# A change to a kernel

A Trainium2 kernel in raw Bass. Each change is traced through the code before it is run; then its result is given, and at the end why.

## The inputs

From the reference program:

~~~python
D_MODEL = 2048
BATCH = 1
SEQ = 256
DEPTH = 1
DILATED_GROUPS = ((128, 1), (512, 4), (2048, 16))
N_ATTN_GROUPS = len(DILATED_GROUPS)
HEADS_PER_GROUP = 4
HEAD_DIM = 128
N_ATTN_HEADS = N_ATTN_GROUPS * HEADS_PER_GROUP
QKV_W = N_ATTN_HEADS * HEAD_DIM
ATTN_OUT = HEADS_PER_GROUP * HEAD_DIM
REL_BUCKETS = 32
REL_MAX_DIST = 2048
D_INNER = 2 * D_MODEL
SSM_HEAD_DIM = 64
SSM_HEADS = D_INNER // SSM_HEAD_DIM
SSM_GROUPS = 8
HEADS_PER_SSM_GROUP = SSM_HEADS // SSM_GROUPS
D_STATE = 128
CONV_K = 4
CHUNK = 128
CONV_DIM = D_INNER + 2 * SSM_GROUPS * D_STATE
D_FF = ((8 * D_MODEL // 3 + 255) // 256) * 256
SPLITS = (QKV_W, QKV_W, QKV_W, D_INNER, CONV_DIM, SSM_HEADS, D_MODEL, D_MODEL)
N_IN = sum(SPLITS)
EPS = 1e-6
BRANCH_WIDTH = D_MODEL // 2
N_BRANCH = 3
PLE_DIM = 256
NORM_EPS = 1e-6
LRU_BLOCK = 64
LRU_BLOCKS = BRANCH_WIDTH // LRU_BLOCK
CONV_WIDTH = 4
LRU_C = 8.0
NSA_HEADS = BRANCH_WIDTH // HEAD_DIM
NSA_KV_HEADS = 2
CMP_BLOCK = 32
CMP_STRIDE = 16
def setup_inputs(seed=0):
    out = dict(first_inputs(seed))
    for name, value in second_inputs(seed + 1).items():
        if name != "x":
            out[name + "_2"] = value
    return out
def setup_inputs(seed=0):
    import zlib
    import numpy as np
    out = dict(_drawn_inputs(seed))
    spreads = {}
    factors = {'b_mod': 3.621,
     'conv_b': 8.0,
     'd_skip': 4.404,
     'ssm_norm_w': 3.161,
     'conv_b_2': 2.744,
     'lru_ba_2': 52.161,
     'lru_bx_2': 22.084,
     'cmp_pos_2': 8.0,
     'nsa_q_gain_2': 8.0,
     'nsa_k_gain_2': 8.0,
     'fox_q_gain_2': 8.0,
     'fox_k_gain_2': 8.0}
    for name, (base, spread) in spreads.items():
        noise = np.random.default_rng([zlib.crc32(name.encode()), seed]).standard_normal(out[name].shape)
        drawn = base * np.exp(spread * noise) if base else spread * noise
        out[name] = jnp.asarray(drawn.astype(out[name].dtype))
    for name, factor in factors.items():
        out[name] = (out[name] * factor).astype(out[name].dtype)
    return out
~~~

## The kernel

This version passes the check below. Parts that the changes do not touch are left out, as marked.

~~~python
from contextlib import ExitStack
import numpy as np
import concourse.bass as bass
from concourse import mybir
F32 = mybir.dt.float32
F32R = mybir.dt.float32r
ALU = mybir.AluOpType
ACT = mybir.ActivationFunctionType
AX = mybir.AxisListType
P = 128
S = 256
D = 2048
DT = D // P
# ... lines 14 to 28 left out
C0, E0 = {}, {}
_c = _e = 0
for _n, _k, _r in PHASES:
    C0[_n], E0[_n] = _c, _e
# ... lines 33 to 53 left out
def wide(i, n):
    return slice(i * n, i * n + n)
def first_and_second_block(nc, w16, w11, wm, cst_d, onehot, xt, pt, wab, cw2, out):
    ctx = ExitStack()
    with ctx:
        BASE = 16512
        CSTB = BASE + 98304
        W = CSTB + 9216
        def sb(name, shape, offset, dt=F32):
            return nc.alloc_sbuf_tensor_at(name, shape, dt, offset=offset)
        def sem(name):
            return ctx.enter_context(nc.semaphore(name))
# ... lines 66 to 86 left out
        rstd = sb("rstd", [P, S], CSTB + 8192)
        def C(name, a=0, n=1):
            return cst[:, CO[name] + a:CO[name] + a + n]
        def Cd(name, a):
            return cst[:, CO[name] + a:CO[name] + a + 1]
        ident = C("ident", 0, 128)
        xT = sb("xT", [P, DT, S], W)
        sqT = sb("sqT", [P, 4, S], W + 16384)
# ... lines 95 to 101 left out
        macd = [sb(f"macd{n}", [P, 512], W + o) for n, o in enumerate((96256, 102400))]
# ... lines 103 to 109 stand in the diff
        qkv = sb("qkv", [P, 36, S], W)
# ... lines 111 to 145 left out
        xq = sb("xq", [P, DT, S], W)
# ... lines 147 to 154 left out
        root3 = sb("root3", [P, S], W + 12288)
        accM = sb("accM", [P, DT, S], W + 16384)
        yb2 = sb("yb2", [P, 8, 2, S], W + 32768, F32R)
        yb_hi, yb_lo = yb2[:, :, 0, :], yb2[:, :, 1, :]
        R2 = W + 49152
        stat = sb("stat", [P, 6, S], R2)
# ... lines 161 to 169 stand in the diff
        lcon = sb("lcon", [P, 6, 8], CSTB + 7968)
        zf = sb("zf", [P, S], CSTB + 6272)
        gn = sb("gn", [P, 2, 24], CSTB + 7296)
        cn = sb("cn", [P, 2, 8], CSTB + 7488)
# ... lines 174 to 189 left out
        fx = sb("fx", [P, 24, S], R2)
        vn3 = sb("vn3", [P, 2, 8, P], R2 + 24576)
        lg3 = sb("lg3", [P, 2, 4, S], R2 + 32768)
# ... lines 193 to 198 stand in the diff
        x1_d = nc.dram_tensor("x1_d", [P, DT * S], F32, kind="Internal").ap()
        ac_d = nc.dram_tensor("ac_d", [SG, 8 * S], F32, kind="Internal").ap()
        x1f_d = nc.dram_tensor("x1f_d", [P, DT * S], F32, kind="Internal").ap()
        e_d = nc.dram_tensor("e_d", [P, DT * S], F32, kind="Internal").ap()
# ... lines 203 to 208 left out
        used = sem("used")
        evac = sem("evac")
# ... lines 211 to 228 left out
        rq, rm, rv, rs = sem("rms_squares"), sem("rms_sum"), sem("rms_recip"), sem("rms_root")
        acts_ok = sem("acts_ok")
# ... lines 231 to 253 left out
        uc_ok, wab_in, lru_mm, lru_g, lru_l, lru_e, lru_w, lru_q, lru_y = (sem("lru_" + n) for n in (
# ... lines 255 to 257 left out
        zf_ok, gn_mm, gn_ok = sem("zf_ok"), sem("gn_mm"), sem("gn_ok")
        kp_ok, cw2_in, kc_mm, kc_ev = sem("kp_ok"), sem("cw2_in"), sem("kc_mm"), sem("kc_ev")
        hq, hm, hv, hr = sem("head_squares"), sem("head_sum"), sem("head_recip"), sem("head_root")
        hn_ok = sem("head_normed")
# ... lines 262 to 268 stand in the diff
            _p += n
# ... lines 270 to 272 left out
        B2, _b = {}, 0
# ... lines 274 to 289 left out
        for name, _, r in PHASES:
            for i in range(r):
# ... lines 292 to 295 left out
                REGION.append((2, 0) if name in ("sp0", "sp1") and i == 2 else ((e + 1) % 2 if triple and i == 0 else E0[name] % 2 if triple else e % 2, 1 if triple and i == 2 else 0))
# ... lines 297 to 304 stand in the diff
                return pw[:, 2, :]
            return accp[:, bank, :] if WIDE[e] else accp[:, bank, half * S:half * S + S]
        def out_of(n):
            by_dve, count = FREED[n - 1]
            return (summed if by_dve else evac), count
# ... lines 310 to 393 left out
        def _(pe):
            def chunk(c, e, rhs, nk=16, start=True, stop=True, after=None):
                if start:
                    pe.wait_ge(*out_of(after or e - 1))
                pe.wait_ge(lo_done, c + 1)
                for k in range(nk):
                    x2 = rhs(k)
                    wh, wl = whi[:, c % 4, k, :], wlo[:, c % 4, k, :]
                    first, last = start and k == 0, stop and k == nk - 1
                    mm = product(acc_of(e), wh, wl, x2, first, last, WIDE[e])
                    if k == 7 or k == nk - 1:
                        mm.then_inc(used, 1)
# ... lines 406 to 418 left out
            def acts(k):
                return act2[:, k]
            def quarters(s):
# ... lines 422 to 424 left out
                for i in range(4):
                    acc = QACC[4 * g + i]
                    for k in range(4):
                        wh, wl = whi[:, c % 4, 4 * i + k, :], wlo[:, c % 4, 4 * i + k, :]
                        first, last = q == 0 and k == 0 and i % 2 == 0, q == 3 and k == 3
# ... lines 430 to 436 stand in the diff
                    pe.wait_ge(quarter_lo, 4 * n + q + 1)
                    for i in range(3):
# ... lines 439 to 446 left out
                        if q == 3:
                            mm.then_inc(used, 2)
# ... lines 449 to 463 left out
                mm.then_inc(mod_used, 1)
# ... lines 465 to 473 stand in the diff
                        if eh >= 2:
                            pe.wait_ge(*out_of(eh - 1))
                        for m in range(ms):
                            for k in range(kts):
                                kk = 8 * h + (r * ms + m) * kts + k
# ... lines 479 to 485 stand in the diff
            rms_summed(1, S, sqX[:, 0, :])
# ... lines 487 to 491 left out
            mod_block(0)
# ... lines 493 to 523 stand in the diff
            pe.wait_ge(oneh_in, 16)
# ... lines 525 to 663 left out
            def late(rhs, k0, sm, n):
                def f(k):
                    if k == k0:
                        pe.wait_ge(sm, n)
                    return rhs(k)
                return f
# ... lines 670 to 679 left out
            for c in range(4):
                pe.wait_ge(lo_done, C0["ap"] + c + 1)
                for h in range(2):
                    e = E0["ap"] + 2 * c + h
                    pe.wait_ge(*out_of(e - 1))
# ... lines 685 to 689 left out
                    mm.then_inc(used, 1)
            eight("ga", acts)
# ... lines 692 to 701 stand in the diff
                for m in range(2):
# ... lines 703 to 708 left out
            pe.wait_ge(hid_ok, 1)
# ... lines 710 to 723 stand in the diff
                    chunk(c, e, acts)
                    return
                def rhs(k):
                    if n == 2 and ph == "a" and k == 0:
                        pe.wait_ge(acts_ok, 7)
# ... lines 729 to 732 left out
                    return yb2[:, k]
# ... lines 734 to 740 stand in the diff
                pe.wait_ge(wab_in, 16 * (i + 1))
# ... lines 742 to 749 left out
            chunk(C0["bf"], E0["bf"], acts)
            def head_sum(n, cols=512):
# ... lines 752 to 759 stand in the diff
                for n in range(len(srcs) // 2):
                    if n0 + n >= 2:
                        pe.wait_ge(tp_ev, n0 + n - 1)
                    for m in range(2):
                        for t in range(2):
                            mm = pe.transpose(pw[:, 2 + (n0 + n) % 2, (2 * m + t) * P:(2 * m + t + 1) * P],
                                              srcs[2 * n + m][:, t * P:(t + 1) * P], ident)
# ... lines 767 to 776 stand in the diff
            pe.wait_ge(kp_ok, 1)
            for j in range(8):
# ... lines 779 to 781 left out
                if j % 4 == 0:
                    pe.wait_ge(*out_of(e - 1))
                for h in range(2):
                    for k in range(4 * h, 4 * h + 4):
# ... lines 786 to 789 left out
# ... lines 790 to 795 stand in the diff
# ... lines 796 to 872 left out
            for c in range(25):
# ... lines 874 to 877 left out
                if c >= 18 and c % 2 == 0:
                    pe.wait_ge(*out_of(E0["fx"] + c))
# ... lines 880 to 883 left out
            for c in range(8):
                chunk(C0["fg"] + c, E0["fg"] + c, acts)
            for n in range(24):
# ... lines 887 to 893 stand in the diff
        def _(act):
            def hi(c):
                if c >= CHUNKS:
                    return
                act.wait_ge(raw_in[c % 4], c // 4 * 16 + 16)
                if c >= 4:
                    act.wait_ge(used, 2 * (c - 4) + 2)
                k = KFO if C0["fo"] <= c < C0["lx"] else 16
                act.activation(whi[:, c % 4, 0:k, :], raw[:, c % 4, 0:k, :], ACT.Copy).then_inc(hi_done, 1)
            def split_hi(c):
                hi(c + 1)
            def take(c, e, out, func=ACT.Copy, n=S, rows=P, **kw):
                act.wait_ge(used, 2 * (c + SHARED[e]) + 2)
                bank, half = REGION[e]
                act.activation(out, accp[0:rows, bank, half * S:half * S + n], func, **kw).then_inc(evac, 1)
            def root(n, o, v):
                act.wait_ge(rv, n)
                act.activation(o, v, ACT.Sqrt).then_inc(rs, 1)
# ... lines 912 to 914 left out
            act.activation(cact[:, :], C("c", 0, 16), ACT.Silu).then_inc(cact_ok, 1)
            act.wait_ge(x_in, 16)
            act.activation(sqX[:, 8:16, :], xT[:, 8:16, :], ACT.Square).then_inc(e_sq, 1)
            for n in range(2):
                act.activation(nudge[:, n:n + 1], C("c", n, 1), ACT.Copy).then_inc(silu_d, 1)
            act.activation(nudge[:, 2:3], C("c"), ACT.Copy).then_inc(s0_ev, 1)
            def hi_quarter(n, src):
                act.wait_ge(quarter, n + 1)
                t = slice(4 * (n % 4), 4 * (n % 4) + 4)
                act.activation(act_hi[:, t, :], src[:, t, :], ACT.Copy).then_inc(quarter_hi, 1)
            def mod_copy(n):
                act.wait_ge(mod_used, 4 * n + 4)
# ... lines 927 to 959 stand in the diff
                act.wait_ge(used, 2 * (C0["qs"] + 9 + g) + 2)
                for i in range(4 * g, 4 * g + 4):
                    act.activation(qkv[:, i, :], QACC[i], ACT.Copy).then_inc(evac, 1)
# ... lines 963 to 966 left out
            act.wait_ge(e_st, 16)
# ... lines 968 to 972 left out
            act.activation(aneg[0:64, :], C("alog")[0:64, :], ACT.Exp).then_inc(spe, 1)
            act.wait_ge(brow_mm, 1)
            for g in range(3):
                ins = act.activation(brow[:, g, :], pw[0:4, g, :], ACT.Copy)
# ... lines 977 to 1117 left out
            act.wait_ge(acts_ok, 2)
            act.dma_start(x1[:, :, :], xt).then_inc(x_in, 16)
            for j in range(16):
                split_hi(C0["wo"] + j + 1)
            hi(C0["fi"] + 2)
# ... lines 1123 to 1140 stand in the diff
            act.wait_ge(used, 2 * C0["fo"])
            act.wait_ge(x1_st, 16)
            act.dma_start(x1r[:, :, :].rearrange("p k n -> p (k n)"), x1_d).then_inc(x1_in, 16)
            for i in range(0, 8):
                for m in range(2):
                    for q in range(4):
# ... lines 1147 to 1157 stand in the diff
                    act.wait_ge(x1f_st, 16)
                hi_quarter(n, accM)
            def biased(ph, n, dst, func):
# ... lines 1161 to 1172 stand in the diff
                    m = n // 3 * 2 + n % 3
                    if m >= 4:
                        act.wait_ge(*out_of(E0["br" + ph] + (m - 4) // 2 * 4 + 2 + m % 2 + 1))
                    elif m == 0 and ph == "a":
                        act.wait_ge(acts_ok, 7)
                    elif m == 0:
                        act.wait_ge(yb_ok, 8 if ph == "b" else 16)
                    take(C0["br" + ph] + n, E0["br" + ph] + n // 3 * 4 + n % 3, tm2[:, m % 4, :], ACT.Sigmoid,
                         bias=C("b2", B2["mg" + ph] + m))
            def gate_take(ph, t):
                split_hi(C0[ph] + t + 1)
                done = 8 if ph == "fg" else 0
                if t == 0:
                    act.wait_ge(*out_of(E0["brb" if ph == "fg" else "bra"] + 32))
                if t >= 4:
                    act.wait_ge(yb_ok, done + t - 3)
                take(C0[ph] + t, E0[ph] + t, tm2[:, t % 4, :], ACT.Silu, bias=C("b2", B2[ph] + t))
            act.wait_ge(pad_ok, 1)
# ... lines 1191 to 1209 stand in the diff
                            act.dma_start(wabs[:, :, :, :], wab[:, 4:8]).then_inc(wab_in, 16)
                        for t in range(4):
                            act.activation(lr[:, t, :], pw[:, t, 0:S], ACT.Sigmoid, bias=C("ba", 4 * i + t))
# ... lines 1213 to 1219 stand in the diff
            act.activation(sft[32:40, 1, :], sft[32:40, 0, :], ACT.Exp, scale=-1.0).then_inc(spe, 1)
            act.wait_ge(*out_of(E0["bf"] + 1))
            act.activation(zf[0:24, :], zf[0:24, :], ACT.Sigmoid).then_inc(zf_ok, 1)
            def head_squares(n, src):
                if n >= 2:
                    act.wait_ge(hm, n - 1)
                act.activation(hq_[:, n % 2, :], src, ACT.Square).then_inc(hq, 1)
# ... lines 1227 to 1232 left out
            for c in range(20):
                if c:
                    split_hi(C0["nq"] + c + 1)
                if c - 3 in NSA_N:
# ... lines 1237 to 1243 stand in the diff
            act.dma_start(cw2s[:, :, :, :], cw2).then_inc(cw2_in, 16)
# ... lines 1245 to 1250 left out
            act.activation(hc[:, :, :, :].rearrange("p x m n -> p (x m n)"), pw[:, 4, 0:120], ACT.Copy).then_inc(hct_ev, 1)
            branch_take("a", 0)
            def copy_out(n, dst):
                act.wait_ge(tp_mm, n + 1)
                act.activation(dst.rearrange("p t m d -> p m t d"),
                               pw[:, 2 + n % 2, :].rearrange("p (m t d) -> p m t d", m=2, t=2), ACT.Copy).then_inc(tp_ev, 1)
# ... lines 1257 to 1264 left out
            def attention(b0, b1, ph):
                for b in range(b0, b1):
# ... lines 1267 to 1270 left out
                    for r in range(4):
                        kw = {"accum_out": sums[:, b % 2, r:r + 1]} if kind else {}
                        ins = act.activation(l[:, r, 0:n], l[:, r, 0:n], ACT.Exp, bias=nmx[:, b % 2, r:r + 1], **kw)
# ... lines 1274 to 1311 left out
            act.wait_ge(acts_ok, 8)
# ... lines 1313 to 1318 stand in the diff
        @block.vector
        def _(dve):
# ... lines 1321 to 1327 left out
            def split_lo(c):
                lo(c + 1)
            def add(c, e, out):
                dve.wait_ge(used, 2 * c + 2)
# ... lines 1332 to 1342 left out
            def pair(hi, lo, src):
                dve.tensor_copy(hi, src)
                dve.drain()
                return dve.tensor_tensor(lo, src, hi.bitcast(F32), ALU.subtract)
            def rms_root(n, ss, v, width, r=None, sems=None):
                r = rstd[:, :] if r is None else r
                sm, sv, sr, tmp, rec = sems
                dve.wait_ge(sm[0], sm[1])
                dve.tensor_scalar(v, ss, 1.0 / width, EPS, ALU.mult, ALU.add)
                dve.drain()
                dve.reciprocal(rec, v).then_inc(sv, 1)
                dve.wait_ge(sr[0], sr[1])
                newton(r, v, tmp)
# ... lines 1356 to 1440 left out
            def modulate(m, src, gain, norm, sh, sc):
# ... lines 1442 to 1445 left out
                for k in range(4 * m, 4 * m + 4):
                    ins = dve.tensor_scalar(src[:, k, :], src[:, k, :], gain[:, k:k + 1], modT[:, sh + k:sh + k + 1],
# ... lines 1448 to 1461 left out
            dve.drain().then_inc(rq, 1)
            lo(0)
            lo(1)
            rms_root(1, pw[:, 4, 0:S], sqT[:, 1, :], D, sems=((rm, 1), rv, (rs, 1), sqT[:, 2, :], sqT[:, 0, :]))
# ... lines 1466 to 1468 left out
            for q in range(4):
# ... lines 1470 to 1473 left out
                modulate(q, xT, gain1, C("n1", 0, 16), 0, 16)
                low_quarter(q, xT)
# ... lines 1476 to 1498 stand in the diff
                split_lo(c + 1)
# ... lines 1500 to 1503 left out
            dve.wait_ge(used, 2 * C0["dt"] + 2)
            dve.tensor_reduce(dtr[:, :], accp[0:64, 0, :].rearrange("p (a n) -> p n a", a=2), AX.X, ALU.add).then_inc(summed, 1)
# ... lines 1506 to 1508 left out
            dve.wait_ge(*out_of(E0["gs"]))
# ... lines 1510 to 1687 left out
            for j in range(16):
# ... lines 1689 to 1694 left out
                if j:
                    ins = gate_a(j - 1)
            ins.then_inc(mg_ok, 1)
            gate_a(15)
            dve.drain().then_inc(acts_ok, 1)
# ... lines 1700 to 1702 left out
            for j in range(16):
# ... lines 1704 to 1706 left out
                ins = add_scaled(c, e, x1[:, j, :], modT[:, 32 + j:33 + j])
# ... lines 1708 to 1710 left out
                dve.tensor_tensor(ssum[:, 0, :], ssum[:, 0, :], sq1[:, 14, :], ALU.add)
# ... lines 1712 to 1718 stand in the diff
                modulate(m, sq1, gain2, C("n2", 0, 16), 48, 64)
# ... lines 1720 to 1724 left out
            dve.drain().then_inc(acts_ok, 1)
            def hidden(f):
                dve.wait_ge(shaped, SH0["fi"] + f + 1)
# ... lines 1728 to 1734 left out
            for j in range(2 * FF_T):
# ... lines 1736 to 1745 left out
                if j % 2:
                    ins = hidden(j // 2)
# ... lines 1748 to 1768 left out
                    dve.scalar_tensor_tensor(ssum[:, 1:2, :], sqt, fin, ssum[:, 1:2, :], ALU.mult, ALU.add)
# ... lines 1770 to 1776 stand in the diff
            dve.scalar_tensor_tensor(w, v3, EPS, w, ALU.mult, ALU.add)
            dve.drain()
# ... lines 1779 to 1785 stand in the diff
                    ins = dve.scalar_tensor_tensor(accM[:, k, :], x1r[:, k, :], lcon[:, k // 8, k % 8:k % 8 + 1], rstd[:, :], ALU.mult, ALU.mult)
                ins.then_inc(quarter, 1)
            normed(0)
            for m in range(1, 4):
                normed(m)
# ... lines 1791 to 1797 stand in the diff
            for n in range(2):
                ins = dve.memset(ub2[:, n, 0:3], 0.0)
            dve.drain().then_inc(pad_ok, 1)
            def conv2(t):
                u, o = ub2[:, t % 2:t % 2 + 1, :], uc[:, one(t), :]
                dve.tensor_scalar(o, u[:, :, 0:S], Cd("cw2", t * 4), Cd("cb2", t), ALU.mult, ALU.add)
                for k in range(1, 4):
                    dve.drain()
                    ins = dve.scalar_tensor_tensor(o, u[:, :, k:k + S], Cd("cw2", t * 4 + k), o, ALU.mult, ALU.add)
                ins.then_inc(post, 1)
            for j in range(8):
                if j == 1:
                    lo(C0["lx"] + 4)
                if j >= 3:
                    split_lo(C0["lx"] + j + 1)
# ... lines 1813 to 1820 stand in the diff
                dve.drain().then_inc(lru_l, 1)
                split_lo(C0["lg"] + 4 * i + 2)
# ... lines 1823 to 1846 stand in the diff
                split_lo(C0["br" + ph] + n + 1)
                if n % 3 == 2:
                    for h in range(2):
# ... lines 1850 to 1852 left out
                        dve.wait_ge(*out_of(e - 1))
                        dve.wait_ge(used, 2 * (C0["br" + ph] + n) + h + 1)
                        dve.tensor_tensor(o, acc_of(e), tm2[:, m % 4, :], ALU.mult).then_inc(summed, 1)
# ... lines 1856 to 1858 left out
                        if ph == "c":
                            dve.drain()
# ... lines 1861 to 1867 stand in the diff
            dve.tensor_scalar(zf[f, :], zf[f, :], -1.0, None, ALU.mult)
# ... lines 1869 to 1873 left out
            dve.tensor_tensor_scan(zf[f, :], sft[f, 0, :], sft[f, 4, :], 0.0, ALU.mult, ALU.add)
# ... lines 1875 to 1886 stand in the diff
                ins = dve.scalar_tensor_tensor(tiles, tiles, gain, hr_[:, :], ALU.mult, ALU.mult)
# ... lines 1888 to 1899 left out
            for c in range(2, 20):
                split_lo(C0["nq"] + c + 1)
# ... lines 1902 to 1907 stand in the diff
# ... lines 1908 to 1917 left out
            rms_root(None, pw[:, 5, 0:30], kcs[:, 3, :], P, kcs[:, 1, :], sems=((hm, 7), hv, (hr, 7), kcs[:, 4, :], kcs[:, 2, :]))
# ... lines 1919 to 2000 left out
            for n in range(24):
# ... lines 2002 to 2004 left out
                if n % 3 == 2:
                    for k in range(n // 3 * 2, n // 3 * 2 + 2):
                        dve.scalar_tensor_tensor(x2T[:, k, :], x2T[:, k, :], C("fin", k), root3[:, :], ALU.mult, ALU.mult)
            dve.drain().then_inc(acts_ok, 1)
# ... lines 2009 to 2025 stand in the diff
# ... lines 2026 to 2074 left out
    w2 = f("w_in_2")[0]
    b2 = f("b_in_2")[0]
# ... lines 2077 to 2094 left out
    chunks += [tiles(w2[:, o2["lx"]]), tiles(w2[:, o2["lg"]]),
               tiles(gates(w2)), tiles(w2[:, o2["q"]]), tiles(w2[:, o2["kv"]]), hidden, merged(0),
               tiles(w2[:, o2["ng"]]), tiles(w2[:, o2["fx"]]), merged(1),
               tiles(w2[:, o2["fg"]]), merged(2),
               tiles(f("w_out_2")[0]),
               tiles(f("w_ple_gate_2")[0])]
# ... lines 2101 to 2122 left out
    put("b2", per_tile(np.concatenate(order)))
# ... lines 2124 to 2132 left out
    put("pleg", per_tile(f("ple_gain_2")[0]))
# ... lines 2134 to 2162 left out
~~~

## The check

Each version is built for the chip and then run in the instruction-level simulator with its race detector on. The run must end, and the outputs must be finite and agree with the reference within bounds. A version can fail by a data race, a semaphore race, a deadlock, NaN or inf, wrong values, a read of memory that it has not written, or a refusal by the build. The simulator fills memory that was never written with NaN and refuses most reads of bytes that still belong to an earlier tile.

## Change 1, to the kernel above

~~~diff
--- before.py
+++ after.py
@@ -103,7 +103,6 @@
         e0T = sb("e0T", [P, DT, S], W + 73728)
         mraw_x = sb("mraw_x", [P, 2, 4, 512], W + 20480)
         sqX = sb("sqX", [P, DT, S], BASE + 65536)
-        sqE = sb("sqE", [P, DT, S], BASE + 81920)
         p_in = sb("p_in", [P, 2, S], W + 90112)
         p2 = sb("p2", [P, 2, 2, S], W + 92160, F32R)
         p_hi, p_lo = p2[:, :, 0, :], p2[:, :, 1, :]
@@ -161,9 +160,10 @@
         tm2 = sb("tm2", [P, 4, S], W + 98304)
         t3 = sb("t3", [P, 2, S], W + 102400)
         uc = sb("uc", [P, 8, S], R2 + 20480)
-        gl = sb("gl", [P, 4, S], R2 + 28672)
+        gl = sb("gl", [P, 8, S], W + 16384)
         lw = sb("lw", [P, 4, S], R2 + 32768)
-        lr, li, lt = (sb(n, [P, 4, S], W + 4096 * k) for k, n in enumerate(("lr", "li", "lt")))
+        lt = sb("lt", [P, 4, S], W + 8192)
+        LR, LI = ([sb(f"{n}{i}", [P, 4, S], W + o + (24576 if i else 0)) for i in range(2)] for n, o in (("lr", 0), ("li", 4096)))
         la = sb("la", [P, 4, S], W + 98304)
         wabs = sb("wabs", [P, 4, 2, P], R2 + 36864)
         ub2 = sb("ub2", [P, 2, 259], R2 + 40960)
@@ -193,6 +193,7 @@
         pT3 = sb("pT3", [P, 2, 8, P], R2 + 40960)
         m2_2 = sb("m2_2", [P, DT, 2, S], W + 65536, F32R)
         m2_hi, m2_lo = m2_2[:, :, 0, :], m2_2[:, :, 1, :]
+        sqF = sb("sqF", [P, DT, S], W + 32768)
         eT = sb("eT", [P, DT, S], W + 16384)
         accp = ctx.enter_context(nc.psum_tensor("accp", [P, 2, 512], F32))
         pw = ctx.enter_context(nc.psum_tensor("pw", [P, 6, 512], F32))
@@ -262,7 +263,7 @@
         hct_mm, hct_ev = sem("hidden_turned"), sem("hidden_moved")
         tm_free = sem("tm_free")
         p_ok, p_land, h_ok = sem("p_ok"), sem("p_land"), sem("h_ok")
-        e_sq, e_ok, e_st, e_in = sem("e_squared"), sem("e_normed"), sem("e_stored"), sem("e_loaded")
+        e_sq, e_st, e_in = sem("squares"), sem("e_stored"), sem("e_loaded")
         SH0, _p = {}, 0
         for name, n in (("fi", 44), ("pg", 16)):
             SH0[name] = _p
@@ -297,8 +298,8 @@
                 SHARED.append(1 if triple and i == 1 else 0)
                 WIDE.append(name in SUMS and not triple)
                 FREED.append((by_dve, _n[by_dve]))
-        QACC = [accp[:, b, wide(h, S)] for b in range(2) for h in range(2)]
-        QACC += [pw[:, b, wide(h, S)] for b in range(1, 5) for h in range(2)]
+        QBANKS = (pw[:, 1, :], pw[:, 2, :], accp[:, 0, :], accp[:, 1, :], pw[:, 3, :], pw[:, 4, :])
+        QACC = [b[:, wide(h, S)] for b in QBANKS for h in range(2)]
         def acc_of(e):
             bank, half = REGION[e]
             if bank == 2:
@@ -430,7 +431,8 @@
                         pe.matmul(acc, wh, act_hi[:, 4 * q + k, :], start=first, stop=False, skip_group_check=True)
                         pe.matmul(acc, wh, act_lo[:, 4 * q + k, :], start=False, stop=False, skip_group_check=True)
                         mm = pe.matmul(acc, wl, act_hi[:, 4 * q + k, :], start=False, stop=last, skip_group_check=True)
-                mm.then_inc(used, 2)
+                if s:
+                    mm.then_inc(used, 2)
             def triple(c, e, n):
                 pe.wait_ge(*out_of(e))
                 for q in range(4):
@@ -465,9 +467,9 @@
             def rms_summed(n, cols, src=ssum[:, :, :].rearrange("p a n -> p (a n)")):
                 pe.wait_ge(rq, n)
                 pe.matmul(pw[:, 4, 0:cols], ones[:, :], src[:, 0:cols], start=True, stop=True).then_inc(rm, 1)
-            def halves(c, e, rhs, kts, ms=1):
+            def halves(c, e, rhs, kts, ms=1, hs=range(2), last=1):
                 pe.wait_ge(lo_done, c + 1)
-                for h in range(2):
+                for h in hs:
                     n = 8 // kts // ms
                     for r in range(n):
                         eh = e + (h * n + r)
@@ -479,7 +481,7 @@
                                 x2 = rhs(k)
                                 acc = accp[:, eh % 2, m * S:(m + 1) * S]
                                 mm = product(acc, whi[:, c % 4, kk, :], wlo[:, c % 4, kk, :], x2, k == 0, k == kts - 1, False)
-                    mm.then_inc(used, 1)
+                    mm.then_inc(used, last if h else 1)
             pe.wait_ge(ones_ok, 1)
             pe.wait_ge(cz_ok, 1)
             pe.wait_ge(p_ok, 1)
@@ -493,31 +495,32 @@
             for j in range(2, 4):
                 mod_rows(1, j)
             mod_block(1)
-            halves(C0["ple"] + 1, E0["ple"] + 4, lambda k: p2[:, k], 2, ms=2)
+            embed = lambda h: halves(C0["ple"] + 1, E0["ple"] + 4, lambda k: p2[:, k], 2, ms=2, hs=(h,), last=3)
+            embed(0)
             for q in range(4):
-                if q == 0:
-                    pe.wait_ge(*out_of(8))
                 quarters(3 * q)
                 if q == 3:
                     quarters(10)
                     quarters(11)
                     continue
                 n = 2 * q + 2
+                if q == 0:
+                    embed(1)
                 for j in range(2, 4):
                     mod_rows(n, j)
+                if q == 0:
+                    pe.wait_ge(*out_of(8))
                 quarters(3 * q + 1)
-                if q == 0:
-                    rms_summed(2, S, sqE[:, 0, :])
                 mod_block(n)
                 for j in range(2, 4):
                     mod_rows(n + 1, j)
                 mod_block(n + 1)
                 if q == 0:
-                    pe.wait_ge(rv, 2)
+                    pe.wait_ge(rv, 1)
                 quarters(3 * q + 2)
             for c in range(C0["qkv"], C0["gs"]):
                 e = E0["qkv"] + c - C0["qkv"]
-                chunk(c, e, acts, after={E0["qkv"]: E0["qs"] + 2, E0["qkv"] + 1: E0["qs"] + 4}.get(e))
+                chunk(c, e, acts, after={E0["qkv"]: E0["qs"] + 6, E0["qkv"] + 1: E0["qs"] + 8}.get(e))
                 if c in MSUM:
                     mod_block(MSUM[c])
             pe.wait_ge(*out_of(E0["qs"] + 12))
@@ -692,10 +695,10 @@
             merged = lambda k: mg2[:, k]
             pe.wait_ge(mg_ok, 1)
             eight("wo", merged, late(merged, 15, acts_ok, 2))
-            rms_summed(3, S)
+            rms_summed(2, S)
             triple(C0["fi"], E0["fi"], 1)
             for c in range(C0["fi"] + 3, C0["fo"]):
-                chunk(c, E0["fi"] + c - C0["fi"], acts)
+                chunk(c, E0["fi"] + c - C0["fi"], acts, after=E0["fi"] + 1 if c == C0["fi"] + 3 else None)
                 if c in MSUM:
                     mod_block(MSUM[c])
             def down(i):
@@ -710,14 +713,12 @@
             down(0)
             for i in range(1, 8):
                 down(i)
-            rms_summed(4, 2 * S)
-            def sixteen(ph, rhs=acts, first=None):
-                def part(i):
-                    for j in range(8):
-                        chunk(C0[ph] + j + 8 * i, E0[ph] + j + 8 * i, first if first and i + j == 0 else rhs)
-                part(0)
-                for i in range(1, 2):
-                    part(i)
+            rms_summed(3, 2 * S)
+            def sixteen(ph, rhs=acts, first=None, then={}):
+                for j in range(16):
+                    chunk(C0[ph] + j, E0[ph] + j, first if first and j == 0 else rhs)
+                    if j in then:
+                        then[j]()
             def branch_chunk(ph, n):
                 c, e = C0["br" + ph] + n, E0["br" + ph] + n // 3 * 4 + n % 3
                 if n % 3 < 2:
@@ -734,7 +735,7 @@
                 halves(c, e, rhs, 8)
             triple(C0["lx"], E0["lx"], 2)
             for j in range(3, 8):
-                chunk(C0["lx"] + j, E0["lx"] + j, acts)
+                chunk(C0["lx"] + j, E0["lx"] + j, acts, after=E0["lx"] + 1 if j == 3 else None)
             for i in range(2):
                 chunk(C0["lg"] + 4 * i, E0["lg"] + 4 * i, acts)
                 pe.wait_ge(uc_ok, 1)
@@ -752,8 +753,6 @@
                 pe.wait_ge(hq, n + 1)
                 if n:
                     pe.wait_ge(hv, n)
-                else:
-                    pe.wait_ge(gn_ok, 1)
                 src = hq_[:, n % 2, :] if cols == 512 else kcs[:, 0, :]
                 pe.matmul(pw[:, 5, 0:cols], ones[:, :], src, start=True, stop=True).then_inc(hm, 1)
             def transposes(srcs, n0):
@@ -767,10 +766,10 @@
                     mm.then_inc(tp_mm, 1)
             for c in range(20):
                 chunk(C0["nq"] + c, E0["nq"] + c, acts)
-                if c == 1:
+                if c == 4:
                     pe.wait_ge(zf_ok, 2)
                     for t in range(2):
-                        mm = pe.transpose(pw[:, 5, t * P:(t + 1) * P], zf[:, t * P:(t + 1) * P], ident)
+                        mm = pe.transpose(pw[:, 4, t * P:(t + 1) * P], zf[:, t * P:(t + 1) * P], ident)
                     mm.then_inc(gn_mm, 1)
                 if c - 2 in NSA_N:
                     head_sum(NSA_N.index(c - 2))
@@ -790,6 +789,7 @@
                         mm = pe.matmul(acc, kp_hi[:, x, kk, :], wl, start=False, stop=kk == 31)
                     mm.then_inc(used, 1)
             pe.wait_ge(*out_of(E0["cmp"] + 2))
+            pe.wait_ge(gn_ok, 1)
             for n in range(4):
                 mm = pe.transpose(pw[:, 4, 30 * n:30 * n + 30], hct[0:30, n // 2, n % 2 * P:n % 2 * P + P], ident[0:30, 0:30])
             mm.then_inc(hct_mm, 1)
@@ -887,7 +887,7 @@
                 branch_chunk("c", n)
             merged2 = lambda k: m2_2[:, k]
             pe.wait_ge(m2_ok, 1)
-            sixteen("w2", merged2, late(merged2, 15, acts_ok, 8))
+            sixteen("w2", merged2, late(merged2, 15, acts_ok, 8), {8: lambda: rms_summed(4, S, sqF[:, 0, :])})
             pe.wait_ge(h_ok, 1)
             sixteen("pg", acts, late(acts, 15, h_ok, 2))
         @block.scalar
@@ -927,33 +927,29 @@
                 act.activation(MACC[n][:, :], pw[:, 0, :], ACT.Copy).then_inc(macc_ok, 1)
             hi(0)
             hi(1)
-            def embed_take(c):
-                for h in range(2):
-                    act.wait_ge(used, 2 * (C0["ple"] + c) + h + 1)
-                    for r in range(2):
-                        m = 8 * c + 4 * h + 2 * r
-                        act.activation(e0T[:, m:m + 2, :], accp[:, r, :].rearrange("p (m n) -> p m n", m=2), ACT.Copy).then_inc(evac, 1)
+            def embed_take(c, h):
+                act.wait_ge(used, 2 * (C0["ple"] + c) + h + 1)
+                for r in range(2):
+                    m = 8 * c + 4 * h + 2 * r
+                    act.activation(e0T[:, m:m + 2, :], accp[:, r, :].rearrange("p (m n) -> p m n", m=2), ACT.Copy).then_inc(evac, 1)
             root(1, rstd[:, :], sqT[:, 0, :])
             mod_copy(0)
-            embed_take(0)
+            embed_take(0, 0)
+            embed_take(0, 1)
             hi(C0["qs"])
             mod_copy(1)
             for q in range(4):
                 c = C0["qs"] + 3 * q
                 hi_quarter(q, xT)
                 if q == 0:
-                    embed_take(1)
+                    embed_take(1, 0)
                 hi(c + 1)
                 if q == 0:
+                    embed_take(1, 1)
                     act.wait_ge(*out_of(8))
-                    act.activation(sqE[:, :, :], e0T[:, :, :], ACT.Square).then_inc(e_sq, 1)
+                    act.dma_start(e_d, e0T[:, :, :].rearrange("p k n -> p (k n)")).then_inc(e_st, 16)
                 hi(c + 2)
                 if q < 3:
-                    if q == 0:
-                        root(2, sqT[:, 3, :], sqT[:, 0, :])
-                    if q == 1:
-                        act.wait_ge(e_ok, 1)
-                        act.dma_start(e_d, e0T[:, :, :].rearrange("p k n -> p (k n)")).then_inc(e_st, 16)
                     hi(c + 3)
             hi(C0["qkv"])
             for g in range(3):
@@ -1123,18 +1119,18 @@
             warm_root()
             act.wait_ge(x1_ok, 1)
             act.dma_start(x1_d, x1[:, :, :].rearrange("p k n -> p (k n)")).then_inc(x1_st, 16)
-            root(3, rstd[:, :], xq[:, 0, :])
+            root(2, rstd[:, :], xq[:, 0, :])
             hi(C0["fi"] + 3)
             for n in range(4, 8):
                 hi_quarter(n, sq1)
             act.wait_ge(acts_ok, 3)
             for j in range(2 * FF_T):
-                if j == 1:
-                    hi(C0["fi"] + 4)
                 if j >= 3:
                     split_hi(C0["fi"] + j + 1)
                 if j < 3:
                     take(C0["fi"] + j, E0["fi"] + j, tf[:, j, :])
+                if j == 1:
+                    hi(C0["fi"] + 4)
                 if j % 2 == 0:
                     shape(E0["fi"] + j, tf[:, j % 4, :], ACT.Silu)
             act.wait_ge(acts_ok, 4)
@@ -1147,11 +1143,11 @@
                         c = C0["fo"] + 4 * m + q + 8 * i
                         split_hi(c + 1)
             hi(C0["lx"] + 2)
-            act.wait_ge(rq, 4)
+            act.wait_ge(rq, 3)
             act.dma_start(x1f_d, x1r[:, :, :].rearrange("p k n -> p (k n)")).then_inc(x1f_st, 16)
             warm_root()
-            root(4, rstd[:, :], stat[:, 2, :])
-            root(5, root3[:, :], stat[:, 3, :])
+            root(3, rstd[:, :], stat[:, 2, :])
+            root(4, root3[:, :], stat[:, 3, :])
             hi(C0["lx"] + 3)
             for n in range(8, 12):
                 if n == 10:
@@ -1161,12 +1157,12 @@
                 for i in range(0, n):
                     for j in range(4):
                         c, e = C0[ph] + j + 4 * i, E0[ph] + j + 4 * i
-                        if (i, j) == (0, 1):
-                            split_hi(c + 2)
                         if j + 4 * i >= 3:
                             split_hi(c + 1)
                         act.wait_ge(post, max(1, j + 4 * i))
                         take(c, e, dst(i, j), func, bias=Cd("b2", i * 4 + (B2[ph] + j)))
+                        if (i, j) == (0, 1):
+                            split_hi(c + 2)
             def branch_take(ph, n):
                 split_hi(C0["br" + ph] + n + 1)
                 if n % 3 < 2:
@@ -1191,19 +1187,23 @@
             act.dma_start(wabs[:, :, :, :], wab[:, 0:4]).then_inc(wab_in, 16)
             biased("lx", 2, lambda i, j: ub2[:, j % 2, 3:259], ACT.Identity)
             for i in range(2):
+                lr, li = LR[i], LI[i]
                 for j in range(4):
                     c, e = C0["lg"] + 4 * i + j, E0["lg"] + 4 * i + j
-                    split_hi(c + 1)
+                    if i == 0 or j:
+                        hi(c + (2 if j < 3 else 3))
+                    if j == 2:
+                        hi(c + 3)
                     if j == 1:
                         act.wait_ge(lru_l, i + 1)
+                        if i:
+                            act.wait_ge(lru_y, 1)
                         act.activation(lt[:, :, :], lr[:, :, :], ACT.Tanh)
                         act.activation(la[:, :, :], lr[:, :, :], ACT.Exp, scale=-1.0).then_inc(lru_e, 1)
                     if j == 2:
                         act.wait_ge(lru_w, i + 1)
                         act.activation(lw[:, :, :], lw[:, :, :], ACT.Sqrt).then_inc(lru_q, 1)
-                    if i and j == 0:
-                        act.wait_ge(lru_y, 1)
-                    take(c, e, gl[:, j, :], ACT.Silu, bias=C("b2", B2["lg"] + 4 * i + j))
+                    take(c, e, gl[:, 4 * i + j, :], ACT.Silu, bias=C("b2", B2["lg"] + 4 * i + j))
                     if j == 0:
                         act.wait_ge(lru_mm, i + 1)
                         if not i:
@@ -1213,7 +1213,6 @@
                             ins = act.activation(li[:, t, :], pw[:, t, S:2 * S], ACT.Sigmoid, bias=C("bx", 4 * i + t))
                         ins.then_inc(lru_g, 1)
             c, e = C0["bf"], E0["bf"]
-            split_hi(c + 1)
             take(c, e, zf[:, :], ACT.Identity, bias=C("b2", B2["bf"]))
             split_hi(c + 2)
             act.wait_ge(spx, 2)
@@ -1237,7 +1236,7 @@
                     head_root(NSA_N.index(c - 3), hr_[:, :], he_[:, :])
                 if c - 2 in NSA_N:
                     if c == 2:
-                        act.wait_ge(gn_ok, 1)
+                        act.wait_ge(lru_y, 2)
                     act.wait_ge(*out_of(E0["nq"] + c))
                     head_squares(NSA_N.index(c - 2), two(nk, c - 2))
                 take(C0["nq"] + c, E0["nq"] + c, nk[:, c, :], ACT.Identity, bias=C("b2", B2["nq"] + c))
@@ -1313,6 +1312,11 @@
             act.dma_start(eT[:, :, :].rearrange("p k n -> p (k n)"), e_d).then_inc(e_in, 16)
             for j in range(16):
                 split_hi(C0["w2"] + j + 1)
+                if j == 3:
+                    act.wait_ge(e_in, 16)
+                    act.activation(sqF[:, :, :], eT[:, :, :], ACT.Square).then_inc(e_sq, 1)
+                if j == 10:
+                    root(5, rstd[:, :], sqF[:, 0, :])
             for j in range(16):
                 split_hi(C0["pg"] + j + 1)
                 shape(E0["pg"] + j, tm2[:, j % 4, :], ACT.Sigmoid)
@@ -1476,23 +1480,11 @@
                 if q == 3:
                     dve.drain().then_inc(acts_ok, 1)
                 lo(c + 1)
-                if q == 0:
-                    dve.wait_ge(e_sq, 2)
-                    for k in (8, 4, 2, 1):
-                        dve.tensor_tensor(sqE[:, 0:k, :], sqE[:, 0:k, :], sqE[:, k:2 * k, :], ALU.add)
-                        dve.drain()
-                    dve.drain().then_inc(rq, 1)
                 lo(c + 2)
                 if q < 3:
                     mod_half(2 * q + 2)
-                if q == 0:
-                    rms_root(2, pw[:, 4, 0:S], sqT[:, 1, :], D, sqT[:, 3, :], sems=((rm, 2), rv, (rs, 2), sqT[:, 2, :], sqT[:, 0, :]))
                 if q < 3:
                     mod_half(2 * q + 3)
-                if q == 1:
-                    for k in range(16):
-                        dve.scalar_tensor_tensor(e0T[:, k, :], e0T[:, k, :], C("pleg", k), sqT[:, 3, :], ALU.mult, ALU.mult)
-                    dve.drain().then_inc(e_ok, 1)
             lo(C0["qkv"])
             lo(C0["qkv"] + 1)
             for c in range(C0["qkv"], C0["dt"]):
@@ -1712,7 +1704,7 @@
             dve.drain().then_inc(rq, 1)
             dve.drain().then_inc(x1_ok, 1)
             lo(C0["fi"] + 2)
-            rms_root(3, pw[:, 4, 0:S], xq[:, 1, :], D, sems=((rm, 3), rv, (rs, 3), xq[:, 2, :], xq[:, 0, :]))
+            rms_root(2, pw[:, 4, 0:S], xq[:, 1, :], D, sems=((rm, 2), rv, (rs, 2), xq[:, 2, :], xq[:, 0, :]))
             wide_rstd = rstd[:, :].rearrange("p (a n) -> p a n", a=1).to_broadcast([P, 4, S])
             for m in range(4):
                 dve.tensor_tensor(sq1[:, 4 * m:4 * m + 4, :], x1[:, 4 * m:4 * m + 4, :], wide_rstd, ALU.mult)
@@ -1770,7 +1762,7 @@
             dve.drain().then_inc(rq, 1)
             lo(C0["lx"] + 2)
             v3, w, rec, rec3, tmp = (stat[:, k, :] for k in range(5))
-            dve.wait_ge(rm, 4)
+            dve.wait_ge(rm, 3)
             dve.tensor_scalar(v3, pw[:, 4, 0:S], 1.0 / D, EPS, ALU.mult, ALU.add)
             dve.tensor_scalar(w, pw[:, 4, S:2 * S], 1.0 / D, None, ALU.mult)
             dve.drain()
@@ -1779,7 +1771,7 @@
             dve.reciprocal(rec, w).then_inc(rv, 1)
             dve.reciprocal(rec3, v3).then_inc(rv, 1)
             dve.tensor_tensor(lcon[:, 0:2, :].rearrange("p a k -> p (a k)"), C("fin", 0, 16), C("ln2", 0, 16), ALU.mult)
-            dve.wait_ge(rs, 4)
+            dve.wait_ge(rs, 3)
             newton(rstd[:, :], w, tmp)
             def normed(m):
                 for k in range(4 * m, 4 * m + 4):
@@ -1791,7 +1783,7 @@
                 low_quarter(7 + m, accM)
             low_quarter(11, accM)
             lo(C0["lx"] + 3)
-            dve.wait_ge(rs, 5)
+            dve.wait_ge(rs, 4)
             newton(root3[:, :], v3, tmp)
             for _ in range(2):
                 dve.drain().then_inc(acts_ok, 1)
@@ -1813,8 +1805,9 @@
                 dve.wait_ge(*out_of(E0["lx"] + j + 1))
                 conv2(j)
             dve.drain().then_inc(uc_ok, 1)
+            split_lo(C0["lg"] + 1)
             for i in range(2):
-                split_lo(C0["lg"] + 4 * i + 1)
+                lr, li = LR[i], LI[i]
                 dve.wait_ge(lru_g, i + 1)
                 for t in range(4):
                     dve.tensor_scalar(lr[:, t, :], lr[:, t, :], lcon[:, 5, 4 * i + t:4 * i + t + 1], None, ALU.mult)
@@ -1823,24 +1816,27 @@
                 dve.wait_ge(lru_e, i + 1)
                 dve.tensor_scalar(lw[:, :, :], lt[:, :, :], 1.0, None, ALU.add)
                 dve.drain()
-                dve.reciprocal(lw[:, :, :], lw[:, :, :])
+                dve.reciprocal(lw[:, 0:2, :], lw[:, 0:2, :])
+                split_lo(C0["lg"] + 4 * i + 3)
+                split_lo(C0["lg"] + 4 * i + 4)
+                dve.reciprocal(lw[:, 2:4, :], lw[:, 2:4, :])
                 dve.drain()
                 dve.scalar_tensor_tensor(lw[:, :, :], lt[:, :, :], 2.0, lw[:, :, :], ALU.mult, ALU.mult).then_inc(lru_w, 1)
                 dve.tensor_tensor(li[:, :, :], li[:, :, :], uc[:, 4 * i:4 * i + 4, :], ALU.mult)
-                split_lo(C0["lg"] + 4 * i + 3)
                 dve.wait_ge(lru_q, i + 1)
                 dve.drain()
                 dve.tensor_tensor(lw[:, :, :], lw[:, :, :], li[:, :, :], ALU.mult)
                 dve.drain()
                 for t in range(4):
                     dve.tensor_tensor_scan(lt[:, t, :], la[:, t, :], lw[:, t, :], 0.0, ALU.mult, ALU.add)
-                split_lo(C0["lg"] + 4 * i + 4)
+                split_lo(C0["lg"] + 4 * i + 5)
                 dve.drain()
                 for t in range(4):
+                    g = gl[:, 4 * i + t, :]
                     dve.wait_ge(*out_of(E0["lg"] + 4 * i + t + 1))
-                    dve.tensor_tensor(gl[:, t, :], gl[:, t, :], lt[:, t, :], ALU.mult)
+                    dve.tensor_tensor(g, g, lt[:, t, :], ALU.mult)
                     dve.drain()
-                    ins = pair(yb_hi[:, 4 * i + t, :], yb_lo[:, 4 * i + t, :], gl[:, t, :])
+                    ins = pair(yb_hi[:, 4 * i + t, :], yb_lo[:, 4 * i + t, :], g)
                 ins.then_inc(lru_y, 1)
             dve.drain().then_inc(acts_ok, 1)
             def branch_post(ph, n):
@@ -1861,7 +1857,6 @@
                             ins = pair(m2_hi[:, m, :], m2_lo[:, m, :], o)
                             if m == 14:
                                 ins.then_inc(m2_ok, 1)
-            split_lo(C0["bf"] + 1)
             split_lo(C0["nq"] + 1)
             dve.wait_ge(*out_of(E0["bf"] + 1))
             f = slice(32, 40)
@@ -1875,12 +1870,9 @@
             dve.tensor_scalar(nudge[:, :], cst[:, CO["ident"] + 32:CO["ident"] + 40], -1.0, None, ALU.mult)
             dve.drain().then_inc(zf_ok, 1)
             split_lo(C0["nq"] + 2)
-            dve.wait_ge(gn_mm, 1)
-            dve.tensor_copy(gn[:, :, :], pw[:, 5, 0:S].rearrange("p (t n) -> p t n", t=2)[:, :, 0:24])
-            dve.tensor_copy(cn[:, :, :], pw[:, 5, 0:S].rearrange("p (t n) -> p t n", t=2)[:, :, 32:40])
             dve.tensor_scalar(C("gnq"), C("gnq"), ATT_SCALE, None, ALU.mult)
             dve.tensor_scalar(C("gfq"), C("gfq"), ATT_SCALE, None, ALU.mult)
-            dve.drain().then_inc(gn_ok, 1)
+            dve.drain()
             def head_norm(n, tiles, gain):
                 rms_root(None, pw[:, 5, 0:512], hv_[:, :], P, hr_[:, :],
                          sems=((hm, n + 1), hv, (hr, n + 1), ht_[:, :], he_[:, :]))
@@ -1902,6 +1894,10 @@
                 if c - 3 in NSA_N:
                     n = NSA_N.index(c - 3)
                     head_norm(n, two(nk, c - 3), C("gnq") if n < 4 else C("gnk"))
+                if c == 5:
+                    dve.wait_ge(gn_mm, 1)
+                    dve.tensor_copy(gn[:, :, :], pw[:, 4, 0:S].rearrange("p (t n) -> p t n", t=2)[:, :, 0:24])
+                    dve.tensor_copy(cn[:, :, :], pw[:, 4, 0:S].rearrange("p (t n) -> p t n", t=2)[:, :, 32:40]).then_inc(gn_ok, 1)
                 if c == 12:
                     dve.wait_ge(*out_of(E0["nq"] + 12))
                     block_tokens()
@@ -2009,17 +2005,27 @@
             for j in range(16):
                 c, e = C0["w2"] + j, E0["w2"] + j
                 split_lo(c + 1)
+                if j == 5:
+                    dve.wait_ge(e_sq, 2)
+                if j in (5, 6):
+                    for k in (8,) if j == 5 else (4, 2, 1):
+                        dve.tensor_tensor(sqF[:, 0:k, :], sqF[:, 0:k, :], sqF[:, k:2 * k, :], ALU.add)
+                        dve.drain()
+                if j == 6:
+                    dve.drain().then_inc(rq, 1)
+                if j == 10:
+                    rms_root(5, pw[:, 4, 0:S], sqF[:, 1, :], D, sems=((rm, 4), rv, (rs, 5), sqF[:, 2, :], sqF[:, 0, :]))
                 add_onto(c, e, x2T[:, j, :])
                 dve.drain()
                 ins = pair(act_hi[:, j, :], act_lo[:, j, :], x2T[:, j, :])
                 if j >= 14:
                     ins.then_inc(h_ok, 1)
-            dve.wait_ge(e_in, 16)
             def finish(m):
                 o = t3[:, m % 2, :]
+                dve.scalar_tensor_tensor(o, eT[:, m, :], C("pleg", m), rstd[:, :], ALU.mult, ALU.mult)
                 dve.wait_ge(shaped, SH0["pg"] + m + 1)
                 dve.drain()
-                dve.tensor_tensor(o, eT[:, m, :], tm2[:, m % 4, :], ALU.mult)
+                dve.tensor_tensor(o, o, tm2[:, m % 4, :], ALU.mult)
                 dve.drain()
                 dve.tensor_tensor(x2T[:, m, :], x2T[:, m, :], o, ALU.add)
                 if m % 4 == 3:
~~~

### Trace

1. The diff in order, facts only.
 - `sqE` goes; `gl` becomes [P,8,S] at W+16384; `lr`/`li` become pairs `LR`/`LI`; `lt` stays at W+8192; `sqF` is new at W+32768.
 - `e_ok` goes and `e_sq` is renamed. `QBANKS` reorders the `QACC` banks.
 - `quarters(0)` no longer increments `used`; `halves` gains `hs` and `last`. The embedding is split around `quarters(0)`; its norm (`rq`/`rm`/`rv`/`rs`) moves to the `w2` phase.
 - `after=` is set for chunks `fi`+3 and `lx`+3; ACT's `hi` order moves there.
 - `lg`: `hi`/`lo` reorder, and the `lru_y` wait moves. `gn` moves from pw bank 5 to bank 4, at c==4/5.
 - `e_d` now holds the raw embedding; `finish` applies `pleg` and `rstd`.

2. Count of `used` at the start (C0 ple=0, qs=2, by the old constants). Chunk 0 gives 2, `embed(0)` gives 3, `quarters(0)` nothing, `embed(1)` adds 3 for 6. `embed_take(1, 0)` waits 3 and `embed_take(1, 1)` waits 4. Could `hi(6)` overwrite slot 2 early? It waits 6, and TensorE finishes matmuls in program order, so `quarters(0)` is done by then. `hi(5)` waits 4, reached only at 6, after both embedding halves. The counts agree again from chunk 2 on.

3. Banks there. `embed(1)` has eh=6,7; each waits `out_of(eh - 1)`, entries 4 and 5, evacuated by `embed_take(1, 0)`. ACT issues that after `hi_quarter(0)`, with nothing needed from `embed(1)`. Group 0 now takes pw 1,2, group 1 accp 0,1, group 2 pw 3,4. `quarters(1)` is preceded by `out_of(8)`, so the embedding has left accp. pw 4 still holds the rms sum until DVE's reciprocal; `pe.wait_ge(rv, 1)` precedes `quarters(2)`. The old code kept pw 1–4 live through mod blocks 2 to 7, so those blocks do not use them. First flags stay on even i, the first half of each bank.

4. `qkv` start: accp bank 0 now holds i=4,5, bank 1 i=6,7. `out_of(E0["qs"] + 6)` means entry 5 freed, and +8 entry 7. These match the reordered banks.

5. The raw store. `act.wait_ge(*out_of(8))` covers ACT's own writes of `e0T` before its DMA. DVE no longer rewrites `e0T`, and the later `act.wait_ge(e_st, 16)` remains. This closes.

6. rms numbering. `rq`/`rm`: start 1, x1 2, final 3 (512 columns), embedding 4. `rv`/`rs`: 1, 2, then 3 and 4 from two reciprocals, then 5. ACT `root(1..5)` and DVE's waits (`rs` 1,2,3,4,5) match; `act.wait_ge(rq, 3)` matches the final norm.

7. Triple banks. For `fi`, entry 0 lies in bank (E0+1)%2 and entries 1,2 share bank E0%2. Chunk E0+3 uses bank (E0+1)%2, so only entry 0 must be free: `out_of(E0+1)`. Chunk E0+4 waits `out_of(E0+3)`, covering entries 1 and 2. Moving `hi(fi+4)` after `take` of j=1 costs no cycle: that take needs only the triple, whose weights are already split. In `lx`, `take` j=1 needs `post` 1, already required by j=0; DVE's `lo(lx+4)` then finds its `hi`.

8. `lg` sequences. ACT `hi` relative to lg: lx ends at 1; i=0 gives 2, 3, 4, 5, 6; i=1 gives 7, 8, 9, 10; `split_hi(bf+2)` gives 11. DVE `lo`: 2 before the loop, then 3, 4, 5, 6, then 7, 8, 9, 10, then `split_lo(nq+1)` gives 11. No repeat or gap.
 Does DVE block ACT? `lo(4)`, `lo(5)` come before `lru_w` 1; ACT issues `hi(4)`, `hi(5)` at j==2 before waiting `lru_w`, needing chunks 0 and 1 done, whose splits exist. For i=1, `hi(8)`, `hi(9)` need chunks 4, 5, split in i=0. `hi(10)` needs chunk 6, split at the end of i=0. There is no cycle.

9. Shared LRU buffers. LR[1] is W+24576..28672, LI[1] W+28672..32768, `gl` W+16384..24576, `root3` W+12288: disjoint. They cover old `accM`, whose readers (ACT `hi_quarter`, DVE `low_quarter`) finish before the `lx` triple. `lt` and `la` are rewritten only after `lru_y` 1, placed before `Tanh`. `lw` is DVE's until `lru_w`. ACT's writes of lr[1], li[1] need no old-buffer wait.
 Could `nk` writes hit these early? ACT has passed `spx` 2, incremented by DVE after the LRU loop. `lru_y` 2 is a further wait before `hq_`.

10. `gn`: PE transposes `zf` into pw 4 after `zf_ok` 2; DVE reads it at c==5 after `gn_mm`; `hct` transposes overwrite pw 4 only after `gn_ok`. `head_sum` uses pw 5, no longer shared with `gn`. The first `head_norm` follows the `gnq` scaling and a drain.

11. `sqF` spans W+32768..49152, exactly `yb2`. ACT writes it at j==3 after `hi(w2+5)`, which waits for chunk w2+1, hence all `brc` matmuls. It ends at R2. DVE waits `e_sq` 2, reduces at j 5 and 6, and gives `rq` 4. PE sums after chunk 8 into idle pw 4; DVE at j==10 waits `rm` 4; ACT has issued `hi(w2+12)` before `root(5)`. Chunk 8 needs nothing later than DVE j=6. `sqF[:, 0, :]` is overwritten by the reciprocal only after `rm` 4.

12. `finish` reads `eT` without its own `e_in` wait. ACT waited `e_in` before squaring, and DVE waited `e_sq` 2, so the order carries over. The product is e·pleg·rstd·gate, the old value. Is `pleg` still intact in `cst`? Its offset is left out; `zf`, `gn`, `cn`, `lcon` sit at CSTB+6272 and up. Whether they lie past `cst` is not printed. The address of `x2T` is also not printed; W+49152..65536 is free for it.

13. Nothing traced fails. The riskiest new access is ACT's write of `sqF` over `yb2`, closed by the `used` wait in `hi(w2+5)`. The residual doubt is the late read of `pleg`. The forecast is a pass.

Verdict before the run: it passes the check (chance of passing: 80 in 100).

### Result

The version passed the check. It also gave the right result on a Trainium2 chip.

## Why change 1 passed

A near version failed with a data race:

~~~text
PsumBankConflict: PSUM bank conflict (core 0): Activation READ(accp) and the earlier PE WRITE(accp) both use PSUM bank 0, partitions 0-31, and nothing orders them: the earlier instruction is PE instruction #166 and engine Activation is only synchronized with PE instructions through #161.
Prior Instruction I-1721 :  PE Matmult out=[dt.float32@accp_set:[[1024, 128], [1, 256]]] in=[dt.float32r@p2_85_set+768:[[1024, 128], [1, 256]], dt.float32r@whi_51_set+3200:[[8192, 128], [1, 128]]] start_tensor_calc=False stop_tensor_calc=False tile_size=(128, 128) tile_position=(0, 0) 
[cut]
~~~

From that version to this one:

~~~diff
--- before.py
+++ after.py
@@ -432,5 +432,6 @@
                         pe.matmul(acc, wh, act_lo[:, 4 * q + k, :], start=False, stop=False, skip_group_check=True)
                         mm = pe.matmul(acc, wl, act_hi[:, 4 * q + k, :], start=False, stop=last, skip_group_check=True)
-                mm.then_inc(used, 2)
+                if s:
+                    mm.then_inc(used, 2)
             def triple(c, e, n):
                 pe.wait_ge(*out_of(e))
@@ -467,5 +468,5 @@
                 pe.wait_ge(rq, n)
                 pe.matmul(pw[:, 4, 0:cols], ones[:, :], src[:, 0:cols], start=True, stop=True).then_inc(rm, 1)
-            def halves(c, e, rhs, kts, ms=1, hs=range(2)):
+            def halves(c, e, rhs, kts, ms=1, hs=range(2), last=1):
                 pe.wait_ge(lo_done, c + 1)
                 for h in hs:
@@ -481,5 +482,5 @@
                                 acc = accp[:, eh % 2, m * S:(m + 1) * S]
                                 mm = product(acc, whi[:, c % 4, kk, :], wlo[:, c % 4, kk, :], x2, k == 0, k == kts - 1, False)
-                    mm.then_inc(used, 1)
+                    mm.then_inc(used, last if h else 1)
             pe.wait_ge(ones_ok, 1)
             pe.wait_ge(cz_ok, 1)
@@ -495,5 +496,5 @@
                 mod_rows(1, j)
             mod_block(1)
-            embed = lambda h: halves(C0["ple"] + 1, E0["ple"] + 4, lambda k: p2[:, k], 2, ms=2, hs=(h,))
+            embed = lambda h: halves(C0["ple"] + 1, E0["ple"] + 4, lambda k: p2[:, k], 2, ms=2, hs=(h,), last=3)
             embed(0)
             for q in range(4):
@@ -1315,5 +1316,5 @@
                     act.wait_ge(e_in, 16)
                     act.activation(sqF[:, :, :], eT[:, :, :], ACT.Square).then_inc(e_sq, 1)
-                if j == 9:
+                if j == 10:
                     root(5, rstd[:, :], sqF[:, 0, :])
             for j in range(16):
~~~

The easiest place to break was the `used` count around the split embedding. ACT's `embed_take(1, 1)` waits `2 * (C0["ple"] + c) + h + 1`, which is 4, then reads accp. In the near version `embed(0)` left `used` at 3 and `quarters(0)` added 2, making 5. The wait could be met before `embed(1)`, issued after `quarters(0)`, had written accp.

The message names that pair: an Activation READ of accp bank 0 against a PE WRITE. The operands fit: `p2` offset 768 is k=1, low half; `whi` offset 3200 is slot 1, tile 9, the first accumulator of h=1, bank 6 % 2 = 0. Activation was synchronized through PE #161, likely the last matmul of `quarters(0)`: the write, #166, is the fifth PE instruction after it.

In the passing version `if s:` removes that increment, and `then_inc(used, last if h else 1)` with `last=3` moves it to the end of `embed(1)`. The count goes from 3 straight to 6, so 4 is reached only when the embedding's last matmul has completed. Later chunks still see 6.

The rule comes from the code: a count releases a reader whichever instruction raised it. The message and the PSUM page agree that one bank and quadrant must not be used by two engines unordered.

The trace in hindsight. Step 2 decided it, recounting 2, 3, 6 against waits of 3, 4 and 6; step 3 covered the banks. It did not spell out that an increment in `quarters(0)` would have met the wait of 4.

Step 3 has false words: "kept pw 1–4 live through mod blocks 2 to 7". In the old `QACC` order pw 1 and 2 were live through those blocks, but the group 2 accumulators in pw 3 and 4 were first written by `quarters(2)` after block 3, so live through blocks 4 to 7 only. Group 2 is still on pw 3 and 4, so the conclusion stands.

Step 9 says that accM's readers finish before the `lx` triple. The triple waits `quarter_lo` one quarter at a time, so they finish only before its last quarter; that still comes ahead of any write to `gl`, `LR[1]` or `LI[1]`.

The message does not concern the last hunk of the repair, `j == 9` to `j == 10`; step 11 covers it by noting that `hi(w2+12)` comes before `root(5)`.

Step 9's `spx` order and step 11's "idle pw 4" rest on left-out lines; step 12's "is free for it" is a guess. The pass settles `pleg` and the `x2T` placement for this build.

To carry over. When work counted on a shared semaphore is split around another producer that increments it, recount each wait against the new order of increments and check that the value cannot be reached before the intended work has completed.
